# A change to a kernel

A Trainium2 kernel in Tile for eight cores. Each change is traced through the code before it is run; then its result is given, and at the end why.

## The inputs

From the reference program:

~~~python
D_MODEL = 1024
BATCH = 1
SEQ = 1024
DEPTH = 2
N_META = 16
N_MIXERS = 2
RMS_EPS = 1e-6
MLA_HEADS = 8
QK_NOPE = 128
QK_ROPE = 64
V_HEAD = 128
Q_LORA = 384
KV_LORA = 256
MLA_WIDTH = MLA_HEADS * V_HEAD
ROPE_BASE = 10000.0
Q_BLOCK = 128
MASK_VALUE = -1e30
LRU_WIDTH = 1024
LRU_BLOCKS = 4
LRU_BLOCK = LRU_WIDTH // LRU_BLOCKS
CONV_WIDTH = 4
LRU_C = 8.0
kernel_name = 'mla_rglru_interleaved_hybrid'
_drawn_inputs = setup_float32
def setup_float32(seed: int = 0) -> dict:
    key = jax.random.key(0)
    ks = jax.random.split(key, 24)
    n_a = (DEPTH + 1) // 2
    n_b = DEPTH // 2
    d = D_MODEL
    f32 = jnp.float32
    def nrm(k, shape, fan_in):
        return jax.random.normal(k, shape, f32) * (fan_in ** -0.5)
    def gain(k, shape):
        return 1.0 + 0.01 * jax.random.normal(k, shape, f32)
    a_in_cols = Q_LORA + KV_LORA + QK_ROPE + MLA_WIDTH
    u0 = jax.random.uniform(ks[17], (n_b, LRU_WIDTH), f32, minval=0.9, maxval=0.999)
    s0 = u0 ** (1.0 / LRU_C)
    lam = jnp.log(s0) - jnp.log1p(-s0)
    return {
        'x': jax.random.normal(ks[0], (BATCH, SEQ, d), f32),
        'meta_tokens': jax.random.normal(ks[1], (N_META, d), f32),
        'a_norm_g': gain(ks[2], (n_a, d)),
        'a_w_in': nrm(ks[3], (n_a, d, a_in_cols), d),
        'a_q_norm_g': gain(ks[4], (n_a, Q_LORA)),
        'a_kv_norm_g': gain(ks[5], (n_a, KV_LORA)),
        'a_w_uq': nrm(ks[6], (n_a, Q_LORA, MLA_HEADS * (QK_NOPE + QK_ROPE)), Q_LORA),
        'a_w_ukv': nrm(ks[7], (n_a, KV_LORA, MLA_HEADS * (QK_NOPE + V_HEAD)), KV_LORA),
        'a_w_out': nrm(ks[8], (n_a, MLA_WIDTH, d), MLA_WIDTH),
        'b_norm_g': gain(ks[9], (n_b, d)),
        'b_w_in': nrm(ks[10], (n_b, d, 2 * LRU_WIDTH), d),
        'b_conv_w': nrm(ks[11], (n_b, CONV_WIDTH, LRU_WIDTH), CONV_WIDTH),
        'b_conv_b': 0.01 * jax.random.normal(ks[12], (n_b, LRU_WIDTH), f32),
        'b_w_rg': nrm(ks[13], (n_b, LRU_BLOCKS, LRU_BLOCK, LRU_BLOCK), LRU_BLOCK),
        'b_b_rg': 0.01 * jax.random.normal(ks[14], (n_b, LRU_WIDTH), f32),
        'b_w_ig': nrm(ks[15], (n_b, LRU_BLOCKS, LRU_BLOCK, LRU_BLOCK), LRU_BLOCK),
        'b_b_ig': 0.01 * jax.random.normal(ks[16], (n_b, LRU_WIDTH), f32),
        'b_lam': lam,
        'b_w_out': nrm(ks[18], (n_b, LRU_WIDTH, d), LRU_WIDTH),
        'final_norm_g': gain(ks[19], (d,)),
    }
def setup_float32(seed=0):
    import zlib
    import numpy as np
    out = dict(_drawn_inputs(seed))
    spreads = {}
    factors = {'a_norm_g': 8.0,
     'a_q_norm_g': 8.0,
     'a_kv_norm_g': 8.0,
     'b_norm_g': 40.448,
     'b_b_rg': 64.0,
     'b_b_ig': 64.0,
     'final_norm_g': 181.113,
     'b_conv_b': 41.364}
    for name, (base, spread) in spreads.items():
        noise = np.random.default_rng([zlib.crc32(name.encode()), seed]).standard_normal(out[name].shape)
        drawn = base * np.exp(spread * noise) if base else spread * noise
        out[name] = __import__('jax').numpy.asarray(drawn.astype(out[name].dtype))
    for name, factor in factors.items():
        out[name] = (out[name] * factor).astype(out[name].dtype)
    return out
def setup_inputs():
    return {k: jnp.asarray(v).astype(jnp.bfloat16) for k, v in setup_float32(0).items()}
~~~

## The kernel

This version passes the check below.

~~~python
from contextlib import ExitStack
import numpy as np
from concourse import mybir, bass
from concourse.libnrt import PhysicalAddress, get_dma_mask_from_physical, logical_to_physical_core_id
BF = mybir.dt.bfloat16
F16 = mybir.dt.float16
F32 = mybir.dt.float32
ALU = mybir.AluOpType
AF = mybir.ActivationFunctionType
AX = mybir.AxisListType
G = [list(range(8))]
ALLAX = ("core_a", "core_b", "hbm")
W = 144
EPS = 1e-6
SC = 192.0 ** -0.5
def input_shard_spec():
    return {
        "a_w_uq": (None, None, ALLAX),
        "a_w_ukv": (None, None, ALLAX),
    }
def _rope_rows(pos):
    inv = 10000.0 ** (-np.arange(0, 64, 2, dtype=np.float64) / 64)
    ang = np.outer(inv, pos.astype(np.float64))
    c, s = np.cos(ang), np.sin(ang)
    cos = np.concatenate([c, c], 0)
    sin = np.concatenate([-s, s], 0)
    return cos, sin
def _consts():
    pc = np.zeros((8, 128, 330), np.float16)
    for r in range(8):
        cos, sin = _rope_rows(np.arange(128 * r, 128 * r + W))
        pc[r, :, 0:W] = np.concatenate([cos, cos], 0)
        pc[r, :, W:2 * W] = np.concatenate([sin, sin], 0)
        m = (np.arange(8) < r).astype(np.float32)
        ma = m.copy(); ma[0] = 0
        mb = 1 - m; mb[0] = 0
        pc[r, 0:16, 288:304] = np.eye(16) * float(r != 0)
        pc[r, 32:48, 288:304] = np.eye(16) * float(r == 0)
        pc[r, :, 304:312] = ma
        pc[r, :, 312:320] = mb
        pc[r, :, 320:328] = m
        pc[r, :, 328] = float(r == 0)
    cos, sin = _rope_rows(np.arange(1040))
    qt = np.concatenate([cos, sin], 0).astype(np.float16)
    ca = np.zeros((128, 400), np.float32)
    ca[:, 0:128] = np.eye(128)
    q, k = np.meshgrid(np.arange(128), np.arange(128), indexing="ij")
    ca[:, 128:256] = np.where(k <= q, 0, -1e30)
    ca[:, 256:384] = 1.0
    q, k = np.meshgrid(np.arange(128), np.arange(16), indexing="ij")
    ca[:, 384:400] = np.where((q < 112) | (k <= q - 112), 0, -1e30)
    return pc, qt, ca
def kernel(tc, ins, outs):
    nc = tc.nc
    out = outs[0]
    pcn, qtn, can = _consts()
    import ml_dtypes
    pc_d = nc.inline_tensor(pcn, "pc_tab")
    qt_d = nc.inline_tensor(qtn, "qt_tab")
    ca_d = nc.inline_tensor(can.astype(ml_dtypes.bfloat16), "ca_tab")
    V, S, P, T, D = nc.vector, nc.scalar, nc.gpsimd, nc.tensor, nc.sync
    with tc.sbuf_pool(name="sb", bufs=1) as sb, tc.sbuf_pool(name="wk", bufs=2) as wk, \
            tc.psum_pool(name="ps", bufs=1) as ps:
        def st(shape, dt, name):
            return sb.tile(shape, dt, name=name)
        paS = ExitStack()
        pa = paS.enter_context(tc.sbuf_pool(name="pa", bufs=1))
        def sA(shape, dt, name):
            return pa.tile(shape, dt, name=name)
        def sB(shape, dt, name):
            return pb_.tile(shape, dt, name=name)
        def psS():
            return ps.tile([128, 1024], F32, name="pS", tag="pS", bufs=3)
        def psX():
            return ps.tile([128, 512], F32, name="pX", tag="pX", bufs=1)
        def psT():
            return ps.tile([128, 1024], F16, name="pT", tag="pT", bufs=1)
        rot = [0]
        def psG():
            rot[0] += 1
            return psS() if rot[0] % 4 else psX()
        def behind(load, trig):
            tc.add_manual_dep(load.ins, trig.ins.name, SYNC, reason="bulk load behind the exchange")
        onr = st([128, W], F16, "onr")
        P.memset(onr[:], 1.0)
        wz = st([128, 512], BF, "wz")
        V.memset(wz[:], 0.0)
        def warm(n):
            pw = psX()
            for _ in range(n):
                T.matmul(pw[:], lhsT=wz[:, 0:128], rhs=wz[:], start=True, stop=True)
        warm(18)
        class Act:
            users, cur = [], None
            def __getattr__(self, n):
                return getattr(nc.scalar, n)
            def activation(self, out, in_, func, **k):
                r = nc.scalar.activation(out, in_, func, **k)
                if func in (AF.Ln, AF.Exp, AF.Tanh, AF.Sqrt):
                    tc.add_manual_dep(r.ins, Act.cur.ins.name, NOSYNC, reason="act table")
                    Act.users.append(r)
                return r
            def table(self, name):
                r = nc.scalar.preload_act_table_set(name)
                for u in Act.users:
                    tc.add_manual_dep(r.ins, u.ins.name, NOSYNC, reason="act table")
                Act.users, Act.cur = [], r
        S = Act()
        SYNC = mybir.DependencyInfo(mybir.DependencyClass.Sync, mybir.DependencyReason.DATA)
        NOSYNC = mybir.DependencyInfo(mybir.DependencyClass.NoSync, mybir.DependencyReason.DATA)
        epc = st([128, 8], F32, "epc")
        for i_, v_ in enumerate((1024 * EPS, 384 * EPS, 256 * EPS, float(np.log(32.0)), EPS)):
            V.memset(epc[:, i_:i_ + 1], v_)
        def rsqrt(dst, src, e, b=None):
            S.activation(dst, src, AF.Ln, bias=epc[:, e:e + 1])
            if b is None:
                S.activation(dst, dst, AF.Exp, scale=-0.5)
            else:
                S.activation(dst, dst, AF.Exp, scale=-0.5, bias=epc[:, b:b + 1])
        pid = nc.sync.partition_id()
        xs = st([128, 1024], BF, "xs")
        xh = st([128, 1024], BF, "xh")
        V.memset(xh[:], 0.0)
        wina = sA([128, 8, 1728], BF, "wina")
        wina_v = ins["a_w_in"].rearrange("o (k p) n -> p (o k) n", p=128)
        S.dma_start(out=xh[32:48, :], in_=ins["meta_tokens"][:, :])
        S.dma_start(out=wina[:, 0:4, 384:704], in_=wina_v[:, 0:4, 384:704])
        x = ins["x"]
        D.dma_start(out=xs[:], in_=x[0, bass.ds(pid * 128, 128), :])
        pc = st([128, 330], F16, "pc")
        D.dma_start(out=xh[0:16, :], in_=x[0, bass.ds((pid * 128 + 1008) % 1024, 16), :])
        ca = st([128, 400], BF, "ca")
        prm = sA([128, 128], BF, "prm")
        prm2 = sA([128, 128], BF, "prm2")
        P.memset(prm[:], 0.0)
        P.memset(prm2[:], 0.0)
        brow = st([128, 2048], BF, "brow")
        rows = {}
        def prow(tile, eng, ti, names):
            off = 0
            for nm, n in names:
                src = ins[nm]
                if nm == "b_conv_w":
                    src = src.rearrange("o j (k p) -> (o j k) p", p=128)
                else:
                    src = src.rearrange("o (k p) -> (o k) p", p=128)
                eng.dma_start(out=tile[off:off + n, :], in_=src)
                rows[nm] = (ti, off, n)
                off += n
        prow(prm, P, 0, [("a_norm_g", 8), ("a_q_norm_g", 3), ("a_kv_norm_g", 2)])
        S.dma_start(out=ca[:], in_=ca_d[:, :])
        S.table("natural_log_exp_and_others")
        D.dma_start(out=pc[:], in_=pc_d[bass.ds(pid, 1), :, :].rearrange("o p c -> p (o c)"))
        prow(prm2, P, 1, [("b_norm_g", 8), ("b_conv_w", 32), ("b_conv_b", 8), ("b_lam", 8)])
        P.memset(brow[:], 0.0)
        P.dma_start(out=brow[0:1, 0:1024], in_=ins["b_b_rg"][:, :])
        P.dma_start(out=brow[0:1, 1024:2048], in_=ins["b_b_ig"][:, :])
        D.dma_start(out=wina[:, 4:8, 384:704], in_=wina_v[:, 4:8, 384:704])
        D.dma_start(out=wina[:, :, 0:384], in_=wina_v[:, :, 0:384])
        wukv = sA([128, 2, 256], BF, "wukv")
        D.dma_start(out=wukv[:], in_=ins["a_w_ukv"].rearrange("o (k p) n -> p (o k) n", p=128))
        wuq = sA([128, 3, 256], BF, "wuq")
        D.dma_start(out=wuq[:, :, 0:192], in_=ins["a_w_uq"].rearrange("o (k p) n -> p (o k) n", p=128))
        qt = sA([128, 1040], F16, "qt")
        D.dma_start(out=qt[:], in_=qt_d[:, :])
        D.dma_start(out=wina[:, :, 704:1472], in_=wina_v[:, :, 704:1472])
        wouta = st([128, 8, 1024], BF, "wouta")
        winb = st([128, 8, 2048], BF, "winb")
        winb_v = ins["b_w_in"].rearrange("o (k p) n -> p (o k) n", p=128)
        wrg = st([128, 8, 256], BF, "wrg")
        wig = st([128, 8, 256], BF, "wig")
        identb = ca[:, 0:128]
        ones = ca[:, 256:384]
        id16 = st([128, 128], F16, "id16")
        V.tensor_copy(id16[:], identb)
        is0 = st([128, 1], F32, "is0")
        V.tensor_copy(is0[:], pc[:, 328:329])
        pps = psG()
        T.matmul(pps[:, 0:128], lhsT=prm[:], rhs=identb, start=True, stop=True)
        prmT = st([128, 128], F32, "prmT")
        V.tensor_copy(prmT[:, 0:16], pps[:, 0:16])
        prmT2 = st([128, 128], F32, "prmT2")
        def pcol(nm):
            t, o, n = rows[nm]
            return (prmT, prmT2)[t][:, o:o + n]
        gqs = st([128, 5], F32, "gqs")
        V.tensor_scalar(gqs[:, 0:3], pcol("a_q_norm_g"), float(384 ** 0.5), None, ALU.mult)
        V.tensor_scalar(gqs[:, 3:5], pcol("a_kv_norm_g"), float(256 ** 0.5), None, ALU.mult)
        wkr = sA([128, 8, 256], BF, "wkr")
        P.tensor_copy(wkr[:, :, 0:64], wina[:, :, 640:704])
        V.tensor_copy(wkr[:, :, 64:128], wina[:, :, 640:704])
        for o, e_ in ((128, V), (192, P)):
            e_.tensor_copy(wkr[:, :, o:o + 32], wina[:, :, 672:704])
            e_.tensor_copy(wkr[:, :, o + 32:o + 64], wina[:, :, 640:672])
        junk = st([128, 1024], BF, "junk")
        junk2 = sA([128, 1024], BF, "junk2")
        ss = st([128, 4], F32, "ss")
        xn = sA([128, 1024], F16, "xn")
        xnh = sA([128, 1024], F16, "xnh")
        S.activation(junk[:], xs[:], AF.Square, accum_out=ss[:, 0:1])
        rsqrt(ss[:, 2:3], ss[:, 0:1], 0, 3)
        V.tensor_scalar(xn[:], xs[:], ss[:, 2:3], None, ALU.mult)
        ssh = st([128, 2], F32, "ssh")
        V.scalar_tensor_tensor(junk2[:, 0:512], xh[:, 0:512], 1.0, xh[:, 0:512], ALU.mult, ALU.mult, accum_out=ssh[:, 0:1])
        S.activation(junk2[:, 512:1024], xh[:, 512:1024], AF.Square, accum_out=ssh[:, 1:2])
        V.tensor_tensor(ss[:, 1:2], ssh[:, 0:1], ssh[:, 1:2], ALU.add)
        rsqrt(ss[:, 3:4], ss[:, 1:2], 0, 3)
        V.tensor_scalar(xnh[:], xh[:], ss[:, 3:4], None, ALU.mult)
        hnT = sA([128, 8, W], F16, "hnT")
        ga = pcol("a_norm_g")
        def groups(n):
            k = 0
            while k < n:
                yield k, min(3, n - k)
                k += 3
        def gview(pt, n):
            return pt[:, 0:n * W].rearrange("p (k t) -> p k t", t=W)
        for k0, n in groups(8):
            pt = psG()
            for i in range(n):
                k = k0 + i
                T.matmul(pt[:, i * W + 16:(i + 1) * W], lhsT=xn[:, k * 128:(k + 1) * 128], rhs=id16[:], start=True, stop=True)
                T.matmul(pt[:, i * W:i * W + 16], lhsT=xnh[:, k * 128:(k + 1) * 128], rhs=pc[:, 288:304], start=True, stop=True)
            V.tensor_tensor(hnT[:, k0:k0 + n, :], gview(pt, n), ga[:, k0:k0 + n].unsqueeze(2).to_broadcast([128, n, W]), ALU.mult)
        lat = sA([128, 6, W], F16, "lat")
        def latent(cols, w, nt):
            pt = psG()
            for i in range(nt):
                for k in range(8):
                    T.matmul(pt[:, i * W:(i + 1) * W], lhsT=w[:, k, cols + i * 128:cols + (i + 1) * 128], rhs=hnT[:, k, :],
                             start=(k == 0), stop=(k == 7))
            return pt
        def latnorm(pt, n, dst, gcol, dim):
            sq = wk.tile([128, 3, W], BF, name="sq")
            S.activation(sq[:, 0:n, :], gview(pt, n), AF.Square)
            pb = psX()
            for i in range(n):
                T.matmul(pb[:, 0:W], lhsT=ones, rhs=sq[:, i, :], start=(i == 0), stop=(i == n - 1))
            rs = wk.tile([128, W], F32, name="rs")
            rsqrt(rs[:], pb[:, 0:W], {384: 1, 256: 2}[dim])
            for i in range(n):
                V.scalar_tensor_tensor(lat[:, dst + i, :], pt[:, i * W:(i + 1) * W], gqs[:, gcol + i:gcol + i + 1], rs[:], ALU.mult, ALU.mult)
        latk = lat[:, 3:6, :].rearrange("p k t -> p (k t)")
        latq = lat[:, 0:3, :].rearrange("p k t -> p (k t)")
        gatk = sA([128, 8, 3 * W], F16, "gatk")
        gatq = sA([128, 8, 3 * W], F16, "gatq")
        ALLG = dict(replica_groups=G, shared_outs=[gatk[:], gatq[:]], sems=2)
        pkv = latent(384, wina, 2)
        pkr = latent(0, wkr, 2)
        latnorm(pkv, 2, 3, 3, 256)
        kt1 = sA([128, W], F32, "kt1")
        kt2 = sA([128, W], F32, "kt2")
        V.tensor_tensor(kt1[:], pkr[:, 0:W], pc[:, 0:W], ALU.mult)
        V.tensor_tensor(kt2[:], pkr[:, W:2 * W], pc[:, W:2 * W], ALU.mult)
        V.tensor_tensor(lat[:, 5, :], kt1[:], kt2[:], ALU.add)
        with tc.collective(**ALLG) as cc:
            nk = cc.remote_dma_broadcast_einops(gatk[:], latk, remote_sem=cc.sems[0], repeat="R p f -> S p R f")
            pq = latent(0, wina, 3)
            latnorm(pq, 3, 0, 0, 384)
            nq = cc.remote_dma_broadcast_einops(gatq[:], latq, remote_sem=cc.sems[1], repeat="R p f -> S p R f")
            cc.wait_inc(cc.sems[0], nk, acquire=[gatk[:]])
            cc.wait_inc(cc.sems[1], nq, acquire=[gatq[:]])
        tq = cc.triggers[-1]
        behind(D.dma_start(out=wina[:, :, 1472:1728], in_=wina_v[:, :, 1472:1728]), tq)
        behind(D.dma_start(out=wouta[:], in_=ins["a_w_out"].rearrange("o (k p) n -> p (o k) n", p=128)), tq)
        behind(D.dma_start(out=winb[:, :, 0:1024], in_=winb_v[:, :, 0:1024]), tq)
        behind(D.dma_start(out=wrg[:], in_=ins["b_w_rg"].rearrange("o g (kk p) j -> p (o g kk) j", p=128)), tq)
        behind(D.dma_start(out=wig[:], in_=ins["b_w_ig"].rearrange("o g (kk p) j -> p (o g kk) j", p=128)), tq)
        V.tensor_copy(wuq[:, :, 192:224], wuq[:, :, 160:192])
        V.tensor_copy(wuq[:, :, 224:256], wuq[:, :, 128:160])
        pps2 = psG()
        T.matmul(pps2[:, 0:128], lhsT=prm2[:], rhs=identb, start=True, stop=True)
        V.tensor_copy(prmT2[:], pps2[:, 0:128])
        gb32 = st([128, 8], F32, "gb32")
        V.tensor_scalar(gb32[:], pcol("b_norm_g"), 32.0, None, ALU.mult)
        convd = st([128, 32, 128], BF, "convd")
        cw = pcol("b_conv_w")
        for j in range(4):
            P.tensor_tensor(convd[:, 8 * j:8 * j + 8, :], identb.unsqueeze(1).to_broadcast([128, 8, 128]),
                            cw[:, 8 * j:8 * j + 8].unsqueeze(2).to_broadcast([128, 8, 128]), ALU.mult)
        S.table("exp_and_others")
        gsil = sA([128, 8, W], F16, "gsil")
        def gate(k0, n):
            pt = psG()
            for i in range(n):
                for k in range(8):
                    c = 704 + (k0 + i) * 128
                    T.matmul(pt[:, i * W:(i + 1) * W], lhsT=wina[:, k, c:c + 128], rhs=hnT[:, k, :], start=(k == 0), stop=(k == 7))
            th = wk.tile([128, 3, W], F32, name="th")
            S.activation(th[:, 0:n, :], gview(pt, n), AF.Tanh, scale=0.5)
            V.tensor_scalar(th[:, 0:n, :], th[:, 0:n, :], 0.5, 0.5, ALU.mult, ALU.add)
            V.tensor_tensor(gsil[:, k0:k0 + n, :], gview(pt, n), th[:, 0:n, :], ALU.mult)
        gate(0, 3)
        gate(3, 3)
        gk = gatk[:].rearrange("p r (k t) -> p r k t", t=W)
        gq = gatq[:].rearrange("p r (k t) -> p r k t", t=W)
        qn = sA([128, 1152], F16, "qn")
        qr = sA([128, 1152], F16, "qr")
        kn = sA([128, 1040], F16, "kn")
        kr = sA([128, 1040], F16, "kr")
        P.memset(qn[:, 0:112], 0.0)
        P.memset(qr[:, 0:112], 0.0)
        vv = sA([128, 9, 129], F16, "vv")
        P.memset(vv[:, :, 128:129], 1.0)
        prob = [sA([128, 1152], F16, f"prob{i}") for i in range(4)]
        for p_ in prob:
            P.memset(p_[:, 0:112], 0.0)
        gm = sA([128, 2, 128], F16, "gm")
        P.memset(gm[:], 0.0)
        orh = sA([128, 8, 128], F16, "orh")
        P.memset(orh[:], 0.0)
        V.tensor_copy(gm[:, :, 112:128], gk[:, 0, 0:2, 0:16])
        V.tensor_copy(kr[:, 0:16], gk[:, 0, 2, 0:16])
        V.tensor_copy(kr[:, 16:1040].rearrange("p (r t) -> p r t", t=128), gk[:, :, 2, 16:W])
        for c in range(2):
            pt = psG()
            for i in range(2):
                T.matmul(pt[:, 0:512], lhsT=wukv[:, i, 0:128], rhs=gk[:, 4 * c:4 * c + 4, i, 16:W], start=(i == 0), stop=(i == 1))
            S.copy(kn[:, 16 + 512 * c:16 + 512 * c + 512], pt[:, 0:512])
        for c in range(3):
            pt = psG()
            bl = range(1 + 4 * c, min(9, 5 + 4 * c)) if c < 2 else [0]
            for n_, b in enumerate(bl):
                for i in range(2):
                    l = gm[:, i, :] if b == 0 else gk[:, b - 1, i, 16:W]
                    T.matmul(pt[:, n_ * 128:(n_ + 1) * 128], lhsT=l, rhs=wukv[:, i, 128:256], start=(i == 0), stop=(i == 1))
            nb = len(bl)
            V.tensor_copy(vv[:, bl[0]:bl[0] + nb, 0:128], pt[:, 0:nb * 128].rearrange("p (b d) -> p b d", d=128))
        pm = psG()
        for i in range(2):
            T.matmul(pm[:, 0:16], lhsT=wukv[:, i, 0:128], rhs=gk[:, 0, i, 0:16], start=(i == 0), stop=(i == 1))
        S.copy(kn[:, 0:16], pm[:, 0:16])
        def qproj(c):
            pt = psG()
            for i in range(3):
                T.matmul(pt[:, 0:512], lhsT=wuq[:, i, 0:128], rhs=gq[:, 4 * c:4 * c + 4, i, 16:W], start=(i == 0), stop=(i == 2))
            S.copy(qn[:, 128 + 512 * c:128 + 512 * c + 512], pt[:, 0:512])
            pt = psG()
            for i in range(3):
                T.matmul(pt[:, 0:512], lhsT=wuq[:, i, 128:256], rhs=gq[:, 4 * c:4 * c + 4, i, 16:W], start=(i == 0), stop=(i == 2))
            V.tensor_tensor(qr[:, 128 + 512 * c:128 + 512 * c + 512], pt[:, 0:512], qt[:, 16 + 512 * c:16 + 512 * c + 512], ALU.mult)
        ob = sA([128, 9, 128], F16, "ob")
        order = [8, 7, 6, 5, 4, 3, 2, 1, 0]
        mxs = {}
        def scores(t):
            i = order[t]
            K = 16 + 128 * i
            pr = prob[t % 4]
            sS = psS()
            ql_ = qn[:, 128 * i:128 * i + 128]
            qr_ = qr[:, 128 * i:128 * i + 128]
            d0 = K - 128 if i else 0
            mx = wk.tile([128, 8], F32, name="mx", bufs=5)
            mxs[t] = mx
            chunks = ([(0, 16, psX()[:, 0:16])] if K > 1024 else [])
            o = 16 if chunks else 0
            for a in range(o, K, 512):
                b = min(a + 512, K)
                chunks.append((a, b, sS[:, a - o:b - o]))
            for ci, (a, b, sv) in enumerate(chunks):
                m0, m1 = max(a, d0), min(b, K)
                hasm = m1 > m0
                T.matmul(sv, lhsT=ql_, rhs=kn[:, a:b], start=True, stop=False)
                T.matmul(sv, lhsT=qr_, rhs=kr[:, a:b], start=False, stop=not hasm)
                if hasm:
                    mk = ca[:, 128 + m0 - d0:128 + m1 - d0] if i else ca[:, 384:400]
                    T.matmul(sv[:, m0 - a:m1 - a], lhsT=identb, rhs=mk, start=False, stop=True)
            n = len(chunks)
            for ci, (a, b, sv) in enumerate(chunks):
                V.tensor_reduce(mx[:, ci:ci + 1], sv, AX.X, ALU.max)
            if n == 3:
                V.tensor_tensor(mx[:, 0:1], mx[:, 0:1], mx[:, 1:2], ALU.max)
            if n == 1:
                V.tensor_scalar(mx[:, 4:5], mx[:, 0:1], -SC, None, ALU.mult)
            else:
                V.tensor_scalar(mx[:, 4:5], mx[:, 0:1], mx[:, n - 1:n], -SC, ALU.max, ALU.mult)
            S.activation(pr[:, 112 + o:112 + K], sS[:, 0:K - o], AF.Exp, bias=mx[:, 4:5], scale=SC)
            if o:
                S.activation(pr[:, 112:128], chunks[0][2], AF.Exp, bias=mx[:, 4:5], scale=SC)
        def transp(t):
            i = order[t]
            pr = prob[t % 4]
            pts = wk.tile([128, 1152], F16, name="pts", bufs=3)
            for c0, c1 in ((0, min(8, i + 1)), (8, i + 1)):
                if c1 <= c0:
                    continue
                pT = psT()
                for b in range(c0, c1):
                    T.transpose(pT[:, (b - c0) * 128:(b - c0 + 1) * 128], pr[:, b * 128:(b + 1) * 128], id16[:])
                h = (c0 + c1 + 1) // 2 if c1 - c0 > 3 else c1
                for b0, b1 in ((c0, h), (h, c1)):
                    if b1 > b0:
                        V.tensor_copy(pts[:, b0 * 128:b1 * 128], pT[:, (b0 - c0) * 128:(b1 - c0) * 128])
            return pts
        def pv(t, pts):
            i = order[t]
            mx = mxs[t]
            po = psX()
            for b in range(i + 1):
                T.matmul(po[:, 0:129], lhsT=pts[:, b * 128:(b + 1) * 128], rhs=vv[:, b, :], start=(b == 0), stop=(b == i))
            V.reciprocal(mx[:, 5:6], po[:, 128:129])
            if i > 2:
                S.activation(ob[:, i, :], po[:, 0:128], AF.Copy, scale=mx[:, 5:6])
            else:
                V.tensor_scalar(ob[:, i, :], po[:, 0:128], mx[:, 5:6], None, ALU.mult)
        def steps(ts):
            for t in ts:
                pts = transp(t)
                if t + 3 < 9:
                    scores(t + 3)
                pv(t, pts)
        with tc.manual_schedule(engines={mybir.EngineType.PE, mybir.EngineType.DVE, mybir.EngineType.Activation}):
            qproj(1)
            scores(0)
            qproj(0)
            pm = psX()
            for i in range(3):
                T.matmul(pm[:, 16:32], lhsT=wuq[:, i, 0:128], rhs=gq[:, 0, i, 0:16], start=(i == 0), stop=(i == 2))
            for i in range(3):
                T.matmul(pm[:, 32:48], lhsT=wuq[:, i, 128:256], rhs=gq[:, 0, i, 0:16], start=(i == 0), stop=(i == 2))
            S.copy(qn[:, 112:128], pm[:, 16:32])
            V.tensor_tensor(qr[:, 112:128], pm[:, 32:48], qt[:, 0:16], ALU.mult)
            scores(1)
            scores(2)
            steps(range(9))
        orx = sA([128, 8, 128], F16, "orx")
        with tc.collective(replica_groups=G, shared_outs=[orx[:], orh[96:128]], sems=1) as cc:
            n1 = cc.remote_dma_broadcast_einops(orx[:], ob[:, 1:9, :], remote_sem=cc.sems[0], rearrange="R p S f -> S p R f")
            n2 = cc.remote_dma_broadcast_einops(orh[96:128], ob[96:128, 0:8, :], remote_sem=cc.sems[0], rearrange="R p S f -> S p R f")
            cc.wait_inc(cc.sems[0], n1 + n2, acquire=[orx[:], orh[96:128]])
        behind(D.dma_start(out=winb[:, :, 1024:2048], in_=winb_v[:, :, 1024:2048]), cc.triggers[-1])
        gate(6, 2)
        S.table("natural_log_exp_and_others")
        yT = sA([128, 8, W], F16, "yT")
        for k0, n in groups(8):
            pt = psG()
            for i in range(n):
                k = k0 + i
                T.matmul(pt[:, i * W + 16:(i + 1) * W], lhsT=orx[:, k, :], rhs=id16[:], start=True, stop=True)
                T.matmul(pt[:, i * W:i * W + 16], lhsT=orh[:, k, :], rhs=id16[:, 112:128], start=True, stop=True)
            V.tensor_tensor(yT[:, k0:k0 + n, :], gview(pt, n), gsil[:, k0:k0 + n, :], ALU.mult)
        hg = st([128, 8, W], BF, "hg")
        h1b = st([128, 8, 128], BF, "h1b")
        sq1 = sA([128, 8, W], BF, "sq1")
        for k0, n in groups(8):
            pt = psG()
            for i in range(n):
                k = k0 + i
                o = slice(i * W, (i + 1) * W)
                for r in range(8):
                    T.matmul(pt[:, o], lhsT=wouta[:, r, k * 128:(k + 1) * 128], rhs=yT[:, r, :], start=(r == 0), stop=False)
                T.matmul(pt[:, i * W + 16:(i + 1) * W], lhsT=xs[:, k * 128:(k + 1) * 128], rhs=identb, start=False, stop=False)
                T.matmul(pt[:, i * W:i * W + 16], lhsT=xh[:, k * 128:(k + 1) * 128], rhs=pc[:, 288:304], start=False, stop=True)
            pv = gview(pt, n)
            V.tensor_tensor(hg[:, k0:k0 + n, :], pv, gb32[:, k0:k0 + n].unsqueeze(2).to_broadcast([128, n, W]), ALU.mult)
            S.activation(sq1[:, k0:k0 + n, :], pv, AF.Square)
            S.copy(h1b[:, k0:k0 + n, :], pv[:, :, 16:W])
        lam = pcol("b_lam")
        l1 = st([128, 8], F32, "l1")
        l2 = st([128, 8], F32, "l2")
        l3 = st([128, 8], F32, "l3")
        l4 = st([128, 8], F32, "l4")
        sp2 = st([128, 8], F32, "sp2")
        V.scalar_tensor_tensor(l1[:], lam, -1.0, lam, ALU.mult, ALU.min)
        S.activation(l1[:], l1[:], AF.Exp)
        V.tensor_scalar(l2[:], l1[:], 1.0, None, ALU.add)
        S.activation(l3[:], l2[:], AF.Ln)
        V.tensor_scalar(l4[:], l2[:], 1.0, None, ALU.is_equal)
        V.tensor_tensor(l3[:], l3[:], l4[:], ALU.add)
        V.scalar_tensor_tensor(l2[:], l2[:], 1.0, l4[:], ALU.subtract, ALU.add)
        V.reciprocal(l2[:], l2[:])
        V.tensor_tensor(l3[:], l3[:], l2[:], ALU.mult)
        V.tensor_tensor(l3[:], l3[:], l1[:], ALU.mult)
        V.tensor_scalar(l4[:], lam, -1.0, 0.0, ALU.mult, ALU.max)
        V.tensor_tensor(l3[:], l3[:], l4[:], ALU.add)
        V.tensor_scalar(sp2[:], l3[:], 4.0, None, ALU.mult)
        pb = psX()
        for k in range(8):
            T.matmul(pb[:, 0:W], lhsT=ones, rhs=sq1[:, k, :], start=(k == 0), stop=(k == 7))
        rs1 = st([128, W], F32, "rs1")
        rsqrt(rs1[:], pb[:, 0:W], 0)
        S.table("exp_and_others")
        paS.close()
        paS = ExitStack()
        pb_ = paS.enter_context(tc.sbuf_pool(name="pb", bufs=1, reuse_waits="tile"))
        woutb = sB([128, 8, 1024], BF, "woutb")
        gfin = sB([128, 1024], BF, "gfin")
        D.dma_start(out=woutb[:], in_=ins["b_w_out"].rearrange("o (k p) n -> p (o k) n", p=128))
        D.dma_start(out=gfin[:], in_=ins["final_norm_g"][:].partition_broadcast(128))
        up = sB([128, 8, 3 + W], F16, "up")
        P.memset(up[:, :, 0:3], 0.0)
        zer = sB([128, 128], F32, "zer")
        P.memset(zer[:], 0.0)
        gs2 = sB([128, 8, 128], BF, "gs2")
        og = sB([128, 8, 1024], BF, "og")
        P.memset(og[:], 0.0)
        def rsb(n):
            return rs1[:].unsqueeze(1).to_broadcast([128, n, W])
        def ugroup(k0, n):
            pt = psG()
            for i in range(n):
                for k in range(8):
                    c = (k0 + i) * 128
                    T.matmul(pt[:, i * W:(i + 1) * W], lhsT=winb[:, k, c:c + 128], rhs=hg[:, k, :], start=(k == 0), stop=(k == 7))
            V.tensor_tensor(up[:, k0:k0 + n, 3:3 + W], gview(pt, n), rsb(n), ALU.mult)
        def ggroup(h):
            pt = psG()
            for i in range(4):
                for k in range(8):
                    c = 1024 + (4 * h + i) * 128
                    T.matmul(pt[:, i * 128:(i + 1) * 128], lhsT=winb[:, k, c:c + 128], rhs=hg[:, k, 16:W], start=(k == 0), stop=(k == 7))
            gz = wk.tile([128, 4, 128], F32, name="gz")
            V.scalar_tensor_tensor(gz[:], pt[:, 0:512].rearrange("p (k t) -> p k t", t=128), 0.5,
                                   rs1[:, 16:W].unsqueeze(1).to_broadcast([128, 4, 128]), ALU.mult, ALU.mult)
            th = wk.tile([128, 4, 128], F32, name="thg")
            S.activation(th[:], gz[:], AF.Tanh)
            V.scalar_tensor_tensor(gs2[:, 4 * h:4 * h + 4, :], th[:], 1.0, gz[:], ALU.add, ALU.mult)
        for k0, n in groups(8):
            ugroup(k0, n)
        ggroup(0)
        uc = sB([128, 8, W], F16, "uc")
        cb = pcol("b_conv_b")
        for k0, n in groups(8):
            pt = psG()
            for i in range(n):
                k = k0 + i
                for j in range(4):
                    T.matmul(pt[:, i * W:(i + 1) * W], lhsT=convd[:, 8 * j + k, :], rhs=up[:, k, j:j + W], start=(j == 0), stop=(j == 3))
            V.tensor_tensor(uc[:, k0:k0 + n, :], gview(pt, n), cb[:, k0:k0 + n].unsqueeze(2).to_broadcast([128, n, W]), ALU.add)
        zz = sB([128, 8, W], F32, "zz")
        aa = sB([128, 8, W], F32, "aa")
        thi = sB([128, 8, W], F16, "thi")
        tt = sB([128, 8, W], F32, "tt")
        bb = sB([128, 8, W], F32, "bb")
        sr = sB([128, 8], F32, "sr")
        def gates(w, off, k0, n):
            pt = psG()
            for i in range(n):
                m = k0 + i
                g_ = m // 2
                for kk in range(2):
                    T.matmul(pt[:, i * W:(i + 1) * W], lhsT=w[:, 2 * g_ + kk, (m % 2) * 128:(m % 2) * 128 + 128], rhs=uc[:, 2 * g_ + kk, :],
                             start=(kk == 0), stop=False)
                T.matmul(pt[:, i * W:(i + 1) * W], lhsT=brow[:, off + m * 128:off + (m + 1) * 128], rhs=onr[:], start=False, stop=True)
            return pt
        for k0, n in groups(8):
            pt = gates(wrg, 0, k0, n)
            thr = wk.tile([128, 3, W], F32, name="thr")
            S.activation(thr[:, 0:n, :], gview(pt, n), AF.Tanh, scale=0.5)
            V.scalar_tensor_tensor(zz[:, k0:k0 + n, :], thr[:, 0:n, :], 1.0, sp2[:, k0:k0 + n].unsqueeze(2).to_broadcast([128, n, W]), ALU.add, ALU.mult)
            S.activation(tt[:, k0:k0 + n, :], zz[:, k0:k0 + n, :], AF.Tanh, scale=0.5)
            S.activation(aa[:, k0:k0 + n, :], zz[:, k0:k0 + n, :], AF.Exp, scale=-1.0)
        ggroup(1)
        for k0, n in groups(8):
            pt = gates(wig, 1024, k0, n)
            S.activation(thi[:, k0:k0 + n, :], gview(pt, n), AF.Tanh, scale=0.5)
            V.scalar_tensor_tensor(bb[:, k0:k0 + n, :], thi[:, k0:k0 + n, :], 1.0, uc[:, k0:k0 + n, :], ALU.add, ALU.mult)
        V.tensor_reduce(sr[:], zz[:, :, 16:W], AX.X, ALU.add)
        stat = sB([128, 16], F32, "stat")
        S.activation(stat[:, 0:8], sr[:], AF.Exp, scale=-1.0)
        S.table("sqrt_and_others")
        hh = sB([128, 8, W], F32, "hh")
        cu = sB([128, 8, 128], F32, "cu")
        for k0, n in groups(8):
            kk = slice(k0, k0 + n)
            sq_ = wk.tile([128, 3, W], F32, name="sqt")
            S.activation(sq_[:, 0:n, :], tt[:, kk, :], AF.Sqrt, scale=0.25)
            V.scalar_tensor_tensor(sq_[:, 0:n, :], aa[:, kk, :], 1.0, sq_[:, 0:n, :], ALU.add, ALU.mult)
            P.memset(sq_[:, 0:n, 0:1], 0.5)
            P.tensor_scalar(sq_[:, 0:n, 0:16], sq_[:, 0:n, 0:16], is0[:, 0:1], None, ALU.mult)
            V.tensor_tensor(bb[:, kk, :], bb[:, kk, :], sq_[:, 0:n, :], ALU.mult)
            for m in range(k0, k0 + n):
                V.tensor_tensor_scan(hh[:, m, :], aa[:, m, :], bb[:, m, :], 0.0, ALU.mult, ALU.add)
        V.tensor_copy(stat[:, 8:16], hh[:, :, W - 1:W].rearrange("p m o -> p (m o)"))
        gst = sB([128, 8, 16], F32, "gst")
        with tc.collective(replica_groups=G, shared_outs=[gst[:]], sems=1) as cc:
            n = cc.remote_dma_broadcast_einops(gst[:], stat[:], remote_sem=cc.sems[0], repeat="R p f -> S p R f")
            cc.wait_inc(cc.sems[0], n, acquire=[gst[:]])
        for m in range(8):
            V.tensor_tensor_scan(cu[:, m, :], aa[:, m, 16:W], zer[:], 1.0, ALU.mult, ALU.add)
        gA = gst[:, :, 0:8].rearrange("p r m -> p m r")
        gH = gst[:, :, 8:16].rearrange("p r m -> p m r")
        a2 = sB([128, 8, 8], F32, "a2")
        h2 = sB([128, 8, 8], F32, "h2")
        v64 = lambda o: pc[:, o:o + 8].unsqueeze(1).to_broadcast([128, 8, 8])
        V.tensor_tensor(a2[:], gA, v64(304), ALU.mult)
        V.tensor_tensor(a2[:], a2[:], v64(312), ALU.add)
        V.tensor_tensor(h2[:], gH, v64(320), ALU.mult)
        cs = sB([128, 8, 8], F32, "cs")
        V.tensor_tensor_scan(cs[:].rearrange("p m r -> p (m r)"), a2[:].rearrange("p m r -> p (m r)"),
                             h2[:].rearrange("p m r -> p (m r)"), 0.0, ALU.mult, ALU.add)
        y2 = sB([128, 8, 128], BF, "y2")
        po = psS()
        for k in range(8):
            T.matmul(po[:, k * 128:(k + 1) * 128], lhsT=h1b[:, k, :], rhs=identb, start=(k % 4 == 0), stop=False, skip_group_check=True)
        for m in range(8):
            V.scalar_tensor_tensor(cu[:, m, :], cu[:, m, :], cs[:, m, 7:8], hh[:, m, 16:W], ALU.mult, ALU.add)
            V.tensor_tensor(y2[:, m, :], cu[:, m, :], gs2[:, m, :], ALU.mult)
            for c in range(2):
                T.matmul(po[:, c * 512:(c + 1) * 512], lhsT=y2[:, m, :], rhs=woutb[:, m, c * 512:(c + 1) * 512], start=False, stop=(m == 7), skip_group_check=True)
        ss2 = sB([128, 2], F32, "ss2")
        pg = sB([128, 1024], F32, "pg")
        S.activation(junk[:], po[:], AF.Square, accum_out=ss2[:, 0:1])
        V.tensor_tensor(pg[:], po[:], gfin[:], ALU.mult)
        S.activation(ss2[:, 1:2], ss2[:, 0:1], AF.Sqrt, scale=1.0 / 1024, bias=epc[:, 4:5])
        V.reciprocal(ss2[:, 1:2], ss2[:, 1:2])
        ow = sB([128, 1024], BF, "ow")
        V.tensor_scalar(ow[:], pg[:], ss2[:, 1:2], None, ALU.mult)
        outr = out[0].rearrange("(r p) f -> p r f", p=128)
        with tc.collective(replica_groups=G, shared_outs=[og[:]], sems=2) as cc:
            for arm in tc.SwitchCoreId([mybir.EngineType.Pool], n=256):
                lg = arm.logical
                rk = lg % 8
                ph = logical_to_physical_core_id(lg - lg % 8, arm.node_id_4, trn_type="TRN2")
                dst = PhysicalAddress.from_phys(ph)
                mask = get_dma_mask_from_physical(arm.pa.phys, ph)
                cc.remote_dma(og[:, rk, :], ow[:], remote_sem=cc.sems[rk // 4], pid=dst.pnc, routing_id=arm.pa.rid, dma_engine_mask=mask)
                if rk == 0:
                    for h in range(2):
                        total = 0
                        for q in range(4 * h, 4 * h + 4):
                            pq_ = logical_to_physical_core_id(lg - lg % 8 + q, arm.node_id_4, trn_type="TRN2")
                            total += bin(get_dma_mask_from_physical(pq_, ph)).count("1")
                        cc.wait_inc(cc.sems[h], total, acquire=[og[:, 4 * h:4 * h + 4, :]])
        D.dma_start(out=outr[:, 0:4], in_=og[:, 0:4])
        S.dma_start(out=outr[:, 4:8], in_=og[:, 4:8])
        paS.close()
~~~

## The check

Each version is built for the chip and then run in the instruction-level simulator with its race detector on. The run must end, and the outputs must be finite and agree with the reference within bounds. A version can fail by a data race, a semaphore race, a deadlock, NaN or inf, wrong values, a read of memory that it has not written, or a refusal by the build. The simulator fills memory that was never written with NaN and refuses most reads of bytes that still belong to an earlier tile. Tile gives a tile its slot at its first write; tiles of one tag take their slots in the order in which the code first writes them, while other ready work may be reordered; a deadlock over slots is found when the kernel is built.

## Change 1, to the kernel above

~~~diff
--- before.py
+++ after.py
@@ -163,7 +163,8 @@
         D.dma_start(out=wuq[:, :, 0:192], in_=ins["a_w_uq"].rearrange("o (k p) n -> p (o k) n", p=128))
         qt = sA([128, 1040], F16, "qt")
         D.dma_start(out=qt[:], in_=qt_d[:, :])
-        D.dma_start(out=wina[:, :, 704:1472], in_=wina_v[:, :, 704:1472])
+        D.dma_start(out=wina[:, :, 704:1088], in_=wina_v[:, :, 704:1088])
+        D.dma_start(out=wina[:, :, 1088:1472], in_=wina_v[:, :, 1088:1472])
         wouta = st([128, 8, 1024], BF, "wouta")
         winb = st([128, 8, 2048], BF, "winb")
         winb_v = ins["b_w_in"].rearrange("o (k p) n -> p (o k) n", p=128)
@@ -280,8 +281,8 @@
                             cw[:, 8 * j:8 * j + 8].unsqueeze(2).to_broadcast([128, 8, 128]), ALU.mult)
         S.table("exp_and_others")
         gsil = sA([128, 8, W], F16, "gsil")
-        def gate(k0, n):
-            pt = psG()
+        def gate(k0, n, pt=None):
+            pt = psG() if pt is None else pt
             for i in range(n):
                 for k in range(8):
                     c = 704 + (k0 + i) * 128
@@ -342,7 +343,8 @@
         ob = sA([128, 9, 128], F16, "ob")
         order = [8, 7, 6, 5, 4, 3, 2, 1, 0]
         mxs = {}
-        def scores(t):
+        exps = {}
+        def smm(t):
             i = order[t]
             K = 16 + 128 * i
             pr = prob[t % 4]
@@ -352,7 +354,7 @@
             d0 = K - 128 if i else 0
             mx = wk.tile([128, 8], F32, name="mx", bufs=5)
             mxs[t] = mx
-            chunks = ([(0, 16, psX()[:, 0:16])] if K > 1024 else [])
+            chunks = ([(0, 16, ps.tile([128, 512], F32, name="pTx", tag="pT", bufs=1)[:, 0:16])] if K > 1024 else [])
             o = 16 if chunks else 0
             for a in range(o, K, 512):
                 b = min(a + 512, K)
@@ -374,9 +376,10 @@
                 V.tensor_scalar(mx[:, 4:5], mx[:, 0:1], -SC, None, ALU.mult)
             else:
                 V.tensor_scalar(mx[:, 4:5], mx[:, 0:1], mx[:, n - 1:n], -SC, ALU.max, ALU.mult)
-            S.activation(pr[:, 112 + o:112 + K], sS[:, 0:K - o], AF.Exp, bias=mx[:, 4:5], scale=SC)
-            if o:
-                S.activation(pr[:, 112:128], chunks[0][2], AF.Exp, bias=mx[:, 4:5], scale=SC)
+            exps[t] = [(pr[:, 112 + o:112 + K], sS[:, 0:K - o])] + ([(pr[:, 112:128], chunks[0][2])] if o else [])
+        def sexp(t):
+            for dst, src in exps[t]:
+                S.activation(dst, src, AF.Exp, bias=mxs[t][:, 4:5], scale=SC)
         def transp(t):
             i = order[t]
             pr = prob[t % 4]
@@ -388,9 +391,9 @@
                 for b in range(c0, c1):
                     T.transpose(pT[:, (b - c0) * 128:(b - c0 + 1) * 128], pr[:, b * 128:(b + 1) * 128], id16[:])
                 h = (c0 + c1 + 1) // 2 if c1 - c0 > 3 else c1
-                for b0, b1 in ((c0, h), (h, c1)):
+                for b0, b1, e_ in ((c0, h, V.tensor_copy), (h, c1, S.copy if i > 3 else V.tensor_copy)):
                     if b1 > b0:
-                        V.tensor_copy(pts[:, b0 * 128:b1 * 128], pT[:, (b0 - c0) * 128:(b1 - c0) * 128])
+                        e_(pts[:, b0 * 128:b1 * 128], pT[:, (b0 - c0) * 128:(b1 - c0) * 128])
             return pts
         def pv(t, pts):
             i = order[t]
@@ -400,18 +403,22 @@
                 T.matmul(po[:, 0:129], lhsT=pts[:, b * 128:(b + 1) * 128], rhs=vv[:, b, :], start=(b == 0), stop=(b == i))
             V.reciprocal(mx[:, 5:6], po[:, 128:129])
             if i > 2:
-                S.activation(ob[:, i, :], po[:, 0:128], AF.Copy, scale=mx[:, 5:6])
-            else:
-                V.tensor_scalar(ob[:, i, :], po[:, 0:128], mx[:, 5:6], None, ALU.mult)
-        def steps(ts):
-            for t in ts:
+                return S.activation(ob[:, i, :], po[:, 0:128], AF.Copy, scale=mx[:, 5:6])
+            return V.tensor_scalar(ob[:, i, :], po[:, 0:128], mx[:, 5:6], None, ALU.mult)
+        def steps():
+            prev = None
+            for t in range(9):
                 pts = transp(t)
+                if prev is not None:
+                    pv(t - 1, prev)
                 if t + 3 < 9:
-                    scores(t + 3)
-                pv(t, pts)
+                    smm(t + 3)
+                    sexp(t + 3)
+                prev = pts
+            return pv(8, prev)
         with tc.manual_schedule(engines={mybir.EngineType.PE, mybir.EngineType.DVE, mybir.EngineType.Activation}):
             qproj(1)
-            scores(0)
+            smm(0)
             qproj(0)
             pm = psX()
             for i in range(3):
@@ -420,16 +427,19 @@
                 T.matmul(pm[:, 32:48], lhsT=wuq[:, i, 128:256], rhs=gq[:, 0, i, 0:16], start=(i == 0), stop=(i == 2))
             S.copy(qn[:, 112:128], pm[:, 16:32])
             V.tensor_tensor(qr[:, 112:128], pm[:, 32:48], qt[:, 0:16], ALU.mult)
-            scores(1)
-            scores(2)
-            steps(range(9))
+            sexp(0)
+            smm(1)
+            sexp(1)
+            smm(2)
+            sexp(2)
+            gate(6, 2, psX())
+            last = steps()
         orx = sA([128, 8, 128], F16, "orx")
         with tc.collective(replica_groups=G, shared_outs=[orx[:], orh[96:128]], sems=1) as cc:
             n1 = cc.remote_dma_broadcast_einops(orx[:], ob[:, 1:9, :], remote_sem=cc.sems[0], rearrange="R p S f -> S p R f")
             n2 = cc.remote_dma_broadcast_einops(orh[96:128], ob[96:128, 0:8, :], remote_sem=cc.sems[0], rearrange="R p S f -> S p R f")
             cc.wait_inc(cc.sems[0], n1 + n2, acquire=[orx[:], orh[96:128]])
         behind(D.dma_start(out=winb[:, :, 1024:2048], in_=winb_v[:, :, 1024:2048]), cc.triggers[-1])
-        gate(6, 2)
         S.table("natural_log_exp_and_others")
         yT = sA([128, 8, W], F16, "yT")
         for k0, n in groups(8):
@@ -461,7 +471,8 @@
         l3 = st([128, 8], F32, "l3")
         l4 = st([128, 8], F32, "l4")
         sp2 = st([128, 8], F32, "sp2")
-        V.scalar_tensor_tensor(l1[:], lam, -1.0, lam, ALU.mult, ALU.min)
+        sp0 = V.scalar_tensor_tensor(l1[:], lam, -1.0, lam, ALU.mult, ALU.min)
+        tc.add_manual_dep(sp0.ins, last.ins.name, NOSYNC, reason="after the attention")
         S.activation(l1[:], l1[:], AF.Exp)
         V.tensor_scalar(l2[:], l1[:], 1.0, None, ALU.add)
         S.activation(l3[:], l2[:], AF.Ln)
~~~

### Trace

1. The diff in order.
 - The load of `wina[:, :, 704:1472]` becomes two loads, 704:1088 and 1088:1472, on the same queue.
 - `gate` takes an optional PSUM tile.
 - `scores` splits into `smm` (matmuls, maxima) and `sexp` (Exp); `exps` holds operand views. The 16-column chunk moves from tag pX to a tile `pTx` of tag pT.
 - `transp` gives its second half copy to ScalarE when `i > 3`.
 - `pv` returns its last instruction; `steps` delays `pv` by one trip.
 - In the manual block `sexp(0)` comes after `qproj(0)` and `pm`, and `gate(6, 2, psX())` enters before `steps()`. The old `gate(6, 2)` after the exchange goes.
 - `sp0` gets a NoSync edge on `last`.

2. Split load. 704+384 = 1088 and 1088+384 = 1472, so there is neither hole nor overlap. `gate(0,3)` reads c = 704 to 1088 and `gate(3,3)` 1088 to 1472. Tile derives the dependency on each write. This closes.

3. PSUM space. pS is 3 × 4096 bytes = 6 banks, pX 1, pT 1: all 8. `pTx` is 512 × 4 = 2048 bytes and `psT` 1024 × 2 = 2048 bytes, so the tag's slot does not grow. The total stays 8 banks.

4. Can the pT slot deadlock? `pTx` is first written by chunk 0 of `smm(0)`, where K = 1040. Its readers are `V.tensor_reduce` and the second Exp of `sexp(0)`. The next pT tile is first written in `transp(0)`, which comes after `sexp(0)`, `smm(1)`, `smm(2)` and the gate on PE. Nothing between needs pT, and the transposes need prob[0], hence `sexp(0)`, anyway. K for t = 1 is 912, so no other trip makes a `pTx`. No cycle.

5. Can the delayed Exp starve pS or pX? Counting `psG` calls: pps 1, hnT 2 to 4, latents 5 to 7, pps2 8, gates 9 and 10, kn 11 and 12, vv 13 to 15, pm 16, `qproj(1)` 17 and 18, `qproj(0)` 19 and 20. So `qproj(0)` takes one pS and then pX. While `sS(0)` is held, one more pS is enough for call 19. The later `pm = psX()` waits for `qr` of call 20, a DVE instruction standing before it. ACT order is the copy of `qproj(0)`, copy of `pm`, then `sexp(0)`; each waits only on earlier PE or DVE work. `smm(1)` and `smm(2)` take the remaining slots. Closed.

6. Does `sexp(0)` still find its data? `mxs[0][:, 4:5]` is written by the DVE maximum in `smm(0)` and its mx tile is one of five. `sS(0)` is released only after its last accessor, which is the Exp. Chunk views are `sS[:, 0:512]` and `[512:1024]`, with `o = 16`; the Exp writes `pr[:, 128:1152]` and `pr[:, 112:128]`. Together with the memset of 0:112, all 1152 columns are covered.

7. The moved gate. c runs 1472 to 1728, loaded by the DMA behind `tq`, whose trigger precedes the attention; the gathered `gk` already needs that exchange. The tile is `psX()` with 2·144 = 288 fp32, inside one bank. Its Tanh is under "exp_and_others", since the change of table comes after the block and carries edges to all registered users. PE waits for the `pm` readers, all earlier in order. DVE waits on the Tanh, which follows `sexp(2)` on ACT. `gsil[:, 6:8, :]` is therefore written before the `yT` multiply reads it.

8. Trips of `steps`.
 - t = 0, i = 8: `transp(0)` splits 0:8 at h = 4, DVE copying 0:4 and ScalarE 4:8; then the second `psT` (block 8) waits for both readers, and DVE copies it. No `pv`. `smm(3)` reuses the pS slot freed by `sexp(0)`; `sexp(3)` writes prob[3].
 - t = 4, i = 4: c1 = 5, h = 3, ScalarE copies 3:5; `pv(3)` runs; `smm(7)` writes prob[3], last read by `transp(3)`.
 - t = 8, i = 0: c1 = 1, h = c1, one DVE copy; `pv(7)`, then `pv(8)` after the loop.
 All nine blocks of `ob` are written.

9. Do mx or pts slots run out? At trip t, `pv(t-1)` precedes `smm(t+3)`, which takes the fifth-older slot, that of t−2, finished one trip earlier. pts has 3 buffers, and t−1 and t are live. At the first write of pts(t) the slot belongs to t−3, read by `pv(t-3)` during trip t−2. Closed.

10. Do ScalarE and VectorE collide in pT? Both halves lie in one bank, and the Trainium skill's PSUM page says that two engines reading one bank × quadrant at once collide, reads against reads included. Tile tracks bank overlap and orders any same-bank pair of two engines within a tensor, reads too, by its semaphores; in the code order DVE goes first. The manual block fixes engine order but does not remove the dependencies. ScalarE reads fp16 from PSUM at an even offset and writes fp16 to SBUF, which that page allows. Closed by the tracking.

11. Cross-engine order in one trip: PE transp(t), pv(t−1), smm(t+3); ACT copy(t), Copy of pv(t−1), Exp(t+3); DVE copies(t), reciprocal(t−1), maxima(t+3). Each wait points to something earlier in all three lists. `po` in pX waits for the previous `po` reader, or the gate's multiply on the first `pv`. No circle.

12. Later `psG` calls shift by one: the output projection starts at 24 (pX, 432 columns), `ugroup` uses 28, conv 32, gates 36 and 40. All need at most 512 columns, and each tile's readers need no second pX tile. `pb = psX()` then waits for call 24's readers only.

13. `sp0` and `last`: both are DVE instructions, `last` being the `tensor_scalar` of `pv(8)` (i = 0), earlier in the code. `pv` is rebound to a view only after `steps()` has run.

14. Weighing: no suspicion stays open. The riskiest new access is the ScalarE half copy of pT beside the DVE copy, closed by Tile's same-bank ordering; next is `pTx` in the pT slot, closed by `sexp(0)` before `transp(0)`. The forecast is that the version passes.

Verdict before the run: it passes the check (chance of passing: 88 in 100).

### Result

The version passed the check.

## Why change 1 passed

A near version deadlocked:

~~~text
concourse.bass_interp.DeadlockException: Deadlock detected!
Tile pX_502 (needed by I-503, InstMatmult from kernel.py::341) is waiting for a slot of tag 'pX' (without tag= or offset=, a tile's tag is its name) of pool 'ps' (bufs=1); all of that tag's slots are held by pX_484.
If the tiles on a line above must be live at the same time, raise bufs= for their tag or give some of them another tag.
Core 0, ins I-504, InstMatmult from kernel.py::341 deadlocked waiting for instruction I-503, InstMatmult from kernel.py::341 to start in instruction I-504
[cut]
~~~

From that version to this one:

~~~diff
--- before.py
+++ after.py
@@ -355,5 +355,5 @@
             mx = wk.tile([128, 8], F32, name="mx", bufs=5)
             mxs[t] = mx
-            chunks = ([(0, 16, psX()[:, 0:16])] if K > 1024 else [])
+            chunks = ([(0, 16, ps.tile([128, 512], F32, name="pTx", tag="pT", bufs=1)[:, 0:16])] if K > 1024 else [])
             o = 16 if chunks else 0
             for a in range(o, K, 512):
~~~

The easiest place to break was the delayed Exp of the first step. `sexp(0)` now stands after `qproj(0)` and the `pm` matmuls, so the 16-column chunk of `smm(0)` stays live across both. The printed line gives that chunk `name="pTx", tag="pT"`. No other pT tile is first written before `transp(0)`, which itself needs `sexp(0)`.

In the near version the chunk was `psX()[:, 0:16]`, in a tag with one slot. Counting `psG` calls, the second call of `qproj(0)` is the 20th, and `rot[0] % 4` is then 0, so it also takes pX. The message has pX_502 waiting while pX_484 holds the slot. By the hunk headers `kernel.py::341` is the `wuq[:, i, 128:256]` matmul, so pX_502 is its tile; tiles of one tag are first written in code order, so the holder pX_484 is the pX tile before it, the chunk. Under the manual order the pX matmul waits for `sexp(0)`. `sexp(0)` stands on ScalarE behind `S.copy(qn[:, 112:128], pm[:, 16:32])`, and the `pm` matmuls stand on TensorE behind the waiting matmul. That is a circle. The rule, in keeping with the message and with `bufs=1`, is that a tag's slot comes free only when its holder's last access is past. The deadlock came at scheduling, so nothing of the near version reached a chip.

The trace in hindsight. The forecast was right, and step 5 decided it: its count puts the 20th `psG` call on pX, and with step 4, which finds no pT tile wanted before `sexp(0)`, the pX and pT doubts close. One clause of step 8 is false: "`smm(7)` writes prob[3]". `smm(7)` only makes the scores and their maxima and stores the views; `sexp(7)` writes prob[3] (7 mod 4 = 3). Step 8's claim that `smm(3)` "reuses the pS slot freed by `sexp(0)`" rests on a guess about slot choice. The pass settles the doubts about pT sharing and pool order in the build and the simulator; it does not show the step 10 bank ordering on a chip (not run).

To carry over. When an instruction that frees a tile is moved later in a manual schedule, count which tag every tile first written in between takes, including those a rotating helper such as `psG` picks. A one-slot tag held across that stretch must not be asked for again before the release, where the release itself waits, on its own engine or through another, for work behind the instruction that asks.
